# A change to a kernel

A Trainium2 kernel in raw Bass for eight cores. Each change is traced through the code before it is run; then its result is given, and at the end why.

## The inputs

From the reference program:

~~~python
D_MODEL = 1024
BATCH = 4
SEQ = 8192
DEPTH = 1
CHUNK = 64
Q_BLOCK = 128
EPS = 1e-6
DA_HEADS = 8
DA_HEAD_DIM = D_MODEL // DA_HEADS // 2
DA_V_DIM = 2 * DA_HEAD_DIM
ROPE_THETA = 500000.0
ROPE_DIM = DA_HEAD_DIM // 4
SG_WIDTH = D_MODEL
SG_GROUPS = 8
SG_GROUP_DIM = SG_WIDTH // SG_GROUPS
SG_WINDOW = 128
MEM_LEN = 256
XA_HEADS = 4
XA_HEAD_DIM = D_MODEL // XA_HEADS
D_FF = 4 * D_MODEL
N_BRANCH = 2
Q_COLS = DA_HEADS * 2 * DA_HEAD_DIM
K_COLS = DA_HEADS * 2 * DA_HEAD_DIM
V_COLS = DA_HEADS * DA_V_DIM
SG_COLS = 2 * SG_WIDTH
GATE_COLS = N_BRANCH * D_MODEL
D_IN = Q_COLS + K_COLS + V_COLS + SG_COLS + GATE_COLS
SPLITS = (Q_COLS, Q_COLS + K_COLS, Q_COLS + K_COLS + V_COLS, Q_COLS + K_COLS + V_COLS + SG_COLS)
kernel_name = "hybrid_diffattn_gmlp_gated_block"
def setup_inputs(seed: int = 0) -> dict:
    key = jax.random.key(seed)
    ks = jax.random.split(key, 32)
    f32 = jnp.float32
    def nrm(k, shape, scale):
        return jax.random.normal(k, shape, f32) * scale
    def gain(k, shape):
        return 1.0 + 0.02 * jax.random.normal(k, shape, f32)
    x = jax.random.normal(ks[0], (BATCH, SEQ, D_MODEL), f32)
    mem = jax.random.normal(ks[1], (BATCH, MEM_LEN, D_MODEL), f32)
    start = jax.random.randint(ks[2], (BATCH, 1), 0, 64, dtype=jnp.int32) * CHUNK
    positions = (start + jnp.arange(SEQ, dtype=jnp.int32)[None, :]).astype(jnp.int32)
    L = DEPTH
    return {
        "x": x,
        "mem": mem,
        "positions": positions,
        "g_mix": gain(ks[3], (L, D_MODEL)),
        "w_in": nrm(ks[4], (L, D_MODEL, D_IN), D_MODEL ** -0.5),
        "lam_q1": nrm(ks[5], (L, DA_HEAD_DIM), 0.1),
        "lam_k1": nrm(ks[6], (L, DA_HEAD_DIM), 0.1),
        "lam_q2": nrm(ks[7], (L, DA_HEAD_DIM), 0.1),
        "lam_k2": nrm(ks[8], (L, DA_HEAD_DIM), 0.1),
        "g_subln": gain(ks[9], (L, DA_V_DIM)),
        "sg_ln_g": gain(ks[10], (L, SG_WIDTH)),
        "sg_ln_b": nrm(ks[11], (L, SG_WIDTH), 0.02),
        "sg_w": nrm(ks[12], (L, SG_GROUPS, SG_WINDOW, SG_WINDOW), SG_WINDOW ** -0.5),
        "sg_b": 1.0 + nrm(ks[13], (L, SG_GROUPS, SG_WINDOW), 0.01),
        "w_branch_attn": nrm(ks[14], (L, V_COLS, D_MODEL), V_COLS ** -0.5),
        "w_branch_sg": nrm(ks[15], (L, SG_WIDTH, D_MODEL), SG_WIDTH ** -0.5),
        "w_out": nrm(ks[16], (L, D_MODEL, D_MODEL), D_MODEL ** -0.5),
        "g_xa": gain(ks[17], (L, D_MODEL)),
        "g_mem": gain(ks[18], (L, D_MODEL)),
        "w_xq": nrm(ks[19], (L, D_MODEL, D_MODEL), D_MODEL ** -0.5),
        "w_xkv": nrm(ks[20], (L, D_MODEL, 2 * D_MODEL), D_MODEL ** -0.5),
        "w_xo": nrm(ks[21], (L, D_MODEL, D_MODEL), D_MODEL ** -0.5),
        "g_ffn": gain(ks[22], (L, D_MODEL)),
        "w_ff1": nrm(ks[23], (L, D_MODEL, D_FF), D_MODEL ** -0.5),
        "w_ff2": nrm(ks[24], (L, D_FF, D_MODEL), D_FF ** -0.5),
        "g_final": gain(ks[25], (D_MODEL,)),
    }
~~~

## The kernel

This version passes the check below. Parts that the changes do not touch are left out, as marked.

~~~python
import math
from contextlib import ExitStack
import numpy as np
import ml_dtypes
import concourse.bass as bass
import concourse.mybir as mybir
from concourse.bass_utils import run_bass_kernel_spmd
F32 = mybir.dt.float32
BF = mybir.dt.bfloat16
I32 = mybir.dt.int32
AF = mybir.ActivationFunctionType
ALU = mybir.AluOpType
AX = mybir.AxisListType
D = 1024
S = 8192
NB = 64
NOWN = 32
NG = 8
# ... lines 19 to 32 left out
class Op:
    __slots__ = ("eng", "dma", "reads", "writes", "emit", "deps", "signal",
                 "tokval", "sem", "idx", "waits", "n_dma")
    def __init__(self, eng, dma, reads, writes, emit, sem=None, n_dma=1):
        self.eng = eng
        self.dma = dma
# ... lines 39 to 53 left out
class Prog:
# ... lines 55 to 58 left out
    def mark(self, name):
        if name not in self.marks:
            self.marks[name] = len(self.ops)
    def op(self, eng, emit, reads=(), writes=(), dma=False, sem=None, n_dma=1):
# ... lines 63 to 69 left out
        o = Op(eng, dma, reads, writes, emit, sem, n_dma)
# ... lines 71 to 73 left out
    def analyze(self):
# ... lines 75 to 95 left out
        for o in self.ops:
            per = {}
            for p in o.deps:
                if p.dma:
                    key = ("dma", p.sem)
                else:
                    key = p.eng
# ... lines 103 to 107 left out
            keep = {}
            lw = last_wait[o.eng]
# ... lines 110 to 117 left out
        for o in self.ops:
            if o.dma:
                key = ("dma", o.sem)
# ... lines 121 to 135 left out
                run[("dma", o.sem)] = o.tokval
        self.final = dict(cnt)
    def emit(self, nc):
# ... lines 139 to 141 left out
                keys.add(("dma", o.sem))
            elif o.signal:
                keys.add(o.eng)
        with ExitStack() as es:
# ... lines 146 to 154 left out
            def make(engname):
                myops = [o for o in self.ops if o.eng == engname]
                def body(e):
                    for o in myops:
                        for key, val in o.waits:
                            e.wait_ge(sems[key], val)
# ... lines 161 to 166 left out
                                i_.then_inc(sems[("dma", o.sem)], 16)
# ... lines 168 to 178 left out
def build_program():
# ... lines 180 to 182 left out
        return nc.dram_tensor(name, list(shape), dt, kind="ExternalInput").ap()
    xp = din("xp", [S, D])
    posd = din("posd", [S], I32)
    memd = din("memb", [256, D])
    wall = din("wall", [44, 128, 4096])
# ... lines 188 to 195 left out
    y = nc.dram_tensor("y", [NOWN * 128, D], F32, kind="ExternalOutput").ap()
    def dscr(name, shape, dt=BF):
        return nc.dram_tensor(name, list(shape), dt).ap()
    wb = dscr("wb", [48, 128, 4096])
# ... lines 200 to 203 left out
    Qd = dscr("Qd", [NG, 8, 128, 512])
    aTd = dscr("aTd", [NG, 128, 8, 512])
    nTd = dscr("nTd", [NG, 128, 4, 1024])
    cosD = dscr("cosD", [8, S], F32)
    sinD = dscr("sinD", [8, S], F32)
    with ExitStack() as es:
        def sb(name, shape, dt):
            return es.enter_context(nc.sbuf_tensor(name, list(shape), dt))
# ... lines 212 to 225 left out
        NWP = 4
        wp = [sb(f"wp{i}", [128, 8, 512], BF) for i in range(NWP)]
        b_wp = bufs("wp", NWP)
# ... lines 229 to 237 left out
        G = sb("G", [128, 8192], BF); b_G = bufs("G", 16)
# ... lines 239 to 262 left out
        hidT = gatesT
# ... lines 264 to 274 left out
        ps = es.enter_context(nc.psum_tensor("ps", [128, 8, 512], F32))
        psb = ps.bitcast(BF)
        b_ps = [Buf(f"ps{i}", excl=True) for i in range(8)]
# ... lines 278 to 283 left out
        def stat(name, n):
            c = smn["n"]
            smn["n"] += n
            assert smn["n"] <= 128
# ... lines 288 to 292 left out
        MVt, _ = stat("mv", 8)
# ... lines 294 to 299 left out
        DENt, _ = stat("den", 16)
        b_den = bufs("den", 4)
        RDX, _ = stat("rdx", 16)
        b_rdx = bufs("rdx", 4)
        def dma(eng, out, in_, rd, wr, sem):
            P.op(eng, lambda e: e.dma_start(out=out, in_=in_), reads=rd, writes=wr, dma=True, sem=sem)
        def mm(out, lhsT, rhs, start, stop, rd, wr):
            P.op("pe", lambda e: e.matmul(out, lhsT, rhs, start=start, stop=stop, skip_group_check=True),
                 reads=rd, writes=wr)
        def tr(out, in_, rd, wr):
            P.op("pe", lambda e: e.transpose(out, in_, ident), reads=list(rd) + [b_cb], writes=wr)
        def act(out, in_, func, rd, wr, **kw):
            P.op("act", lambda e: e.activation(out=out, in_=in_, func=func, **kw), reads=rd, writes=wr)
        def tt(out, a, b, op, rd, wr, eng="dve"):
            P.op(eng, lambda e: e.tensor_tensor(out=out, in0=a, in1=b, op=op), reads=rd, writes=wr)
        def ts(out, a, s1, s2, op0, op1, rd, wr):
            if op1 is None:
                P.op("dve", lambda e: e.tensor_scalar(out=out, in0=a, scalar1=s1, scalar2=None, op0=op0),
                     reads=rd, writes=wr)
            else:
                P.op("dve", lambda e: e.tensor_scalar(out=out, in0=a, scalar1=s1, scalar2=s2, op0=op0, op1=op1),
# ... lines 321 to 324 left out
        def copy(out, a, rd, wr, eng="dve"):
            P.op(eng, lambda e: e.tensor_copy(out, a), reads=rd, writes=wr)
        def memset(out, v, wr, rd=(), eng="dve"):
            P.op(eng, lambda e: e.memset(out, v), reads=rd, writes=wr)
        def rsqrt(out, in_, scale, eps, rd, wr):
            act(out, in_, AF.Ln, list(rd) + [b_cf], wr, scale=scale, bias=eps)
            act(out, out, AF.Exp, wr, wr, scale=-0.5)
        cast_bufs = {}
        cast_list = list(range(24, 28)) + list(range(20, 24)) + list(range(6, 14)) + list(range(14, 20))
        for i in range(4):
            cast_list += [28 + 2 * i, 29 + 2 * i, 36 + 2 * i, 37 + 2 * i]
        def emit_cast():
            if cast_list:
                mark = Buf("mark")
                P.ops[-1].writes.append(mark)
                n = cast_list.pop(0)
                cast_bufs[n] = Buf(f"cast{n}")
                dma("pool", wb[n], wall[n], [mark], [cast_bufs[n]], f"cast{len(cast_list) % 4}")
        b_wM = Buf("wM")
        b_wVW = Buf("wVW")
        def pan(w, kg, cg):
# ... lines 346 to 352 stand in the diff
        POST_PANELS = [win(6), win(7), win(8), win(9), win(10), win(11), win(12), win(13)]
        for cg in range(2):
            POST_PANELS += [pan(wb_ba, 0, cg), pan(wb_bs, 0, cg)]
        for wb_ in (wb_out, wM, wVW):
            POST_PANELS += [pan(wb_, 0, 0), pan(wb_, 0, 1)]
        for half in range(2):
            for cgl in range(4):
                cg = half * 4 + cgl
                POST_PANELS.append(pan(wb_ff1, 0, cg))
            for cg in range(2):
                for kgl in range(2):
# ... lines 364 to 373 stand in the diff
                    stage_panel(wst["loaded"])
# ... lines 375 to 398 stand in the diff
                return 4
            bst["n"] += 1
            return (4, 0, 1, 2, 3)[bst["n"] % 5]
        nst = {"nb": 0, "st": 0, "x": 0, "t": 0}
        def nxt(k, n):
            v = nst[k] % n
# ... lines 405 to 407 left out
        now = {"it": 0}
        def later(n, f):
            tasks.append((now["it"] + n, len(tasks), f))
        def run_tasks(upto=None):
            did = False
            while True:
                due = [t for t in tasks if upto is not None or t[0] <= now["it"]]
                if not due:
                    return did
                t = min(due, key=lambda z: z[0])
                tasks.remove(t)
                did = bool(t[2]()) or did
        def force(c):
            while not c["done"]:
                t = min(tasks, key=lambda z: z[0])
                tasks.remove(t)
                t[2]()
        def norm_chain(src, b_src, row, on_act, then=None, final=None):
# ... lines 426 to 441 left out
            def scale():
                dst = nb[n_][:] if final is None else src
                stt(dst, src, RS, vrep[row][:], ALU.mult, ALU.mult, list(b_src) + [b_rs, b_vrep[row]],
                    [b_nb[n_]] if final is None else b_src)
                c["done"] = True
                if then is not None:
                    then()
                if final is not None:
                    final()
            if on_act and flags["tail"]:
                stats()
                root()
                later(1, scale)
            elif on_act:
# ... lines 456 to 458 left out
                later(1, first)
                later(2, scale)
            else:
                stats()
                later(1, root)
                later(2, scale)
            return c
        def bn_block(src, b_src, st, b_st):
            P.op("dve", lambda e: e.bn_stats(st[:, 0:6], src[:, 0:512]), reads=b_src, writes=[b_st])
            P.op("dve", lambda e: e.bn_stats(st[:, 6:12], src[:, 512:1024]), reads=list(b_src) + [b_st], writes=[b_st])
        def transpose8(src, b_src, dst, b_dst, eng="dve"):
            bk = bbank()
            for kc in range(8):
                tr(psb[:, bk, kc * 128:(kc + 1) * 128], src[:, kc * 128:(kc + 1) * 128], b_src, [b_ps[bk]])
            if eng == "dve":
                copy(dst, psb[:, bk, :], [b_ps[bk]], b_dst)
            else:
                act(dst, psb[:, bk, :], AF.Copy, [b_ps[bk]], b_dst)
        def group(lhs, rhs, rd, n=8, out=None):
            bk = bbank()
            o = ps[:, bk, :] if out is None else out(bk)
            for kc in range(n):
                mm(o, lhs(kc), rhs(kc), kc == 0, kc == n - 1, rd(kc), [b_ps[bk]])
            return bk
        def load_x():
# ... lines 484 to 487 left out
            dma("sp", h[:, n % 4, :], xp[n * 128:(n + 1) * 128, :], [], [b_h[n % 4]], f"h{n % 4}")
# ... lines 489 to 493 left out
        def table_load(g):
            if g >= NG:
                return
            for t, d_, b_d, b_t, nm in ((cosT, cosD, b_cosD, b_cos, "cos"), (sinT, sinD, b_sinD, b_sin, "sin")):
                dma("sp", t[:], bass.AP(d_.tensor, g * 1024, [[0, 16], [S, 8], [1, 1024]]), [b_d], [b_t], nm)
        def rope_tile(second, bk, view, dst, b_dst):
            pv_ = ps[:, bk, :].rearrange("p (b t) -> p b t", t=128)
# ... lines 501 to 503 left out
            if not second:
                tt(v3(T[0]), pv_, cv, ALU.mult, [b_ps[bk], b_cos], [b_T[0]])
                tt(v3(T[1]), pv_, sv, ALU.mult, [b_ps[bk], b_sin], [b_T[1]])
            else:
                tt(v3(T[2]), pv_, sv, ALU.mult, [b_ps[bk], b_sin], [b_T[2]])
                tt(v3(T[3]), pv_, cv, ALU.mult, [b_ps[bk], b_cos], [b_T[3]])
# ... lines 510 to 514 left out
        def p1_body(g, nxt_pre):
            def T_(b):
# ... lines 517 to 520 left out
                transpose8(nb[n_], [b_nb[n_]], G[:, b * 1024:(b + 1) * 1024], b_G[2 * b:2 * b + 2])
                if b % 2 == 0:
                    dma("sp", nTd[g, :, b // 2, :], G[:, b * 1024:(b + 1) * 1024], b_G[2 * b:2 * b + 2],
# ... lines 524 to 526 left out
            def proj(b, s):
                return group(lambda kc: nT8[:, b, kc, :], lambda kc: wp[s][:, kc, :],
                             lambda kc: [b_wp[s]] + b_G[2 * b:2 * b + 2])
            def store(kind, half):
                t, b_t = kst[half] if kind == "k" else qst[half]
                for c in range(4):
                    r0 = (half * 4 + c) * 8
                    if kind == "k":
                        o = bass.AP(Kt.tensor, r0 * S + g * 1024, [[64 * S, 16], [S, 8], [1, 1024]])
                        b_o = b_Kt[g][half * 4 + c]
                    else:
                        o = bass.AP(Qd.tensor, g * 8 * 128 * 512 + r0 * 512, [[64 * 512, 16], [512, 8], [1, 512]])
                        b_o = b_Qd[g][half * 4 + c]
                    n = len(b_t) // 4
                    dma("sp", o, t[:, c, :], b_t[n * c:n * (c + 1)], [b_o], f"{kind}st{half}")
            def feature_unit(kind, half, s, c, th):
                if kind == "k":
                    t, b_t = kst[half]
                    b0, bs_ = th * 4, 1
                else:
                    t, b_t = qst[half]
                    b0, bs_ = 0, 2
                bk = group(lambda kc: wp[s][:, kc, c * 128:(c + 1) * 128],
                           lambda kc: nT8[:, b0:b0 + 4 * bs_:bs_, kc, :],
                           lambda kc: [b_wp[s]] + b_G[2 * b0:2 * b0 + 8 * bs_])
# ... lines 552 to 556 left out
                if half == 0 and c < 2:
                    rope_tile(c == 1, bk, lambda z: z[:].rearrange("p (b t) -> p b t", t=128)[:, b0:b0 + 4 * bs_:bs_, :],
                              dst, bd)
                else:
                    copy(dst(c), ps[:, bk, :], [b_ps[bk]], bd(c))
            T_(0)
            yield "item"
# ... lines 564 to 572 stand in the diff
                elif kind == "k":
                    units = [("k", c, th) for th in range(2) for c in range(4)]
                else:
                    units = [("q", c, 0) for c in range(4)]
                for j, (_, u, th) in enumerate(units):
                    if kind == "v":
                        t, b_t = vst[half]
                        bk = proj(u, s)
                        act(t[:, :, u, 0:128], ps[:, bk, :].rearrange("p (h e) -> p h e", e=128), AF.Copy,
                            [b_ps[bk]], b_t)
# ... lines 583 to 595 stand in the diff
                        yield "item"
                    hook(g)
                if kind == "v":
                    t, b_t = vst[half]
                    dma("sp", Vs[half * 4:half * 4 + 4, :, g * 8 * 129:(g + 1) * 8 * 129].rearrange("h p e -> p h e"),
                        t.rearrange("p h b e -> p h (b e)"), b_t, [b_Vs[g][half]], f"vst{half}")
                else:
                    store(kind, half)
            def go():
                flags["p1"] = g + 1
                kv_pump()
            later(9, go)
# ... lines 608 to 625 left out
        def xprep_pre():
# ... lines 627 to 631 left out
            def chains():
                for b in range(2):
                    xpc.append(norm_chain(h[:, b, :], [b_h[b]], 0, False))
            later(9, chains)
        def xprep_body(nxt_pre):
            for b in range(2):
# ... lines 638 to 640 left out
                yield "item"
# ... lines 642 to 644 left out
            for pn in range(4):
                s = take(XP_PANELS[pn])
                for c2 in range(2):
                    bk = bbank()
                    for cc in range(2):
                        ctl = c2 * 2 + cc
                        for kc in range(8):
                            mm(ps[:, bk, cc * 256:(cc + 1) * 256], wp[s][:, kc, ctl * 128:(ctl + 1) * 128],
                               nT[:, 0:2, kc, :], cc == 0 and kc == 0, kc == 7, [b_wp[s]] + b_nT[0:2], [b_ps[bk]])
# ... lines 654 to 659 stand in the diff
            transpose8(SV[:, 0:1024], b_S, WsT[:].rearrange("p g i -> p (g i)"), [b_WsT])
            yield "item"
            Mst = G[:].rearrange("p (k c) -> p k c", c=1024)
            wqT = AX_[:].rearrange("p (c d) -> p c d", d=1024)
            for pn in range(2):
                s = take(XP_PANELS[4 + pn])
                for hl in range(2):
                    hx = pn * 2 + hl
                    for cc in range(2):
                        c4 = hl * 2 + cc
                        bk = bbank()
                        for kc in range(8):
# ... lines 672 to 677 stand in the diff
                        for kk in range(2):
                            kc = k2 * 2 + kk
                            for cc in range(2):
                                c4 = hl * 2 + cc
                                mm(ps[:, bk, kk * 256:(kk + 1) * 256], wqT[:, c4, kc * 128:(kc + 1) * 128],
                                   kx[:, hx * 2 + cc, :], kk == 0 and cc == 0, cc == 1,
                                   b_A[2 * c4:2 * c4 + 2] + b_U, [b_ps[bk]])
                        copy(Mst[:, k2 * 2:k2 * 2 + 2, hx * 256:(hx + 1) * 256],
                             ps[:, bk, :].rearrange("p (k c) -> p k c", c=256), [b_ps[bk]], b_G[4 * k2:4 * k2 + 4])
                        yield "item"
                free_panel()
            for cg in range(2):
                dma("sp", wb[44 + cg].rearrange("p (k c) -> p k c", c=512), Mst[:, :, cg * 512:(cg + 1) * 512], b_G,
                    [b_wM], "wM")
            VWst = h.bitcast(BF)[:, :, :].rearrange("p a b -> p (a b)").rearrange("p (k c) -> p k c", c=1024)
            for pn in range(2):
                s = take(XP_PANELS[6 + pn])
                for hx in range(4):
                    for mb in range(2):
                        bk = bbank()
                        for cc in range(2):
# ... lines 699 to 704 stand in the diff
                dma("sp", wb[46 + cg].rearrange("p (k c) -> p k c", c=512), VWst[:, :, cg * 512:(cg + 1) * 512], b_h,
                    [b_wVW], "wVW")
            flags["xprep"] = True
            pump_panels()
        def post_pre(g):
            dma("sp", nT[:].rearrange("p b k t -> p b (k t)"), nTd[g], [b_nTd[g]], b_nT, "nTl")
        def post_body(g, nxt_pre):
            dma("sp", aT, aTd[g], [b_aTd[g]], b_A, "aTl")
            def feat(s, ctl, src, b_src):
                return group(lambda kc: wp[s][:, kc, ctl * 128:(ctl + 1) * 128], lambda kc: src(kc),
                             lambda kc: [b_wp[s]] + b_src(kc))
# ... lines 716 to 725 left out
            yield "solo"
            for cg in range(2):
                s = take(win(6 + cg))
                for ctl in range(4):
                    ct = cg * 4 + ctl
                    bk = feat(s, ctl, lambda kc: nT[:, :, kc, :], lambda kc: b_nT)
                    act(uT[:, ct, :], ps[:, bk, :], AF.Gelu_apprx_tanh, [b_ps[bk]], [b_U[ct]])
                free_panel()
                yield "item"
            for cg in range(2):
                s = take(win(8 + cg))
                for b in range(4):
                    bk = group(lambda kc: nT[:, b, kc, :], lambda kc: wp[s][:, kc, :], lambda kc: [b_wp[s], b_nT[b]])
                    act(h[:, b, cg * 512:(cg + 1) * 512], ps[:, bk, :], AF.Gelu_apprx_tanh, [b_ps[bk]], [b_h[b]])
# ... lines 740 to 746 left out
                free_panel()
                yield "item"
            for cg in range(4):
                s = take(win(10 + cg))
                for ctl in range(4):
                    ct = cg * 4 + ctl
                    bk = feat(s, ctl, lambda kc: nT[:, :, kc, :], lambda kc: b_nT)
                    act(gatesT[:, ct, :], ps[:, bk, :], AF.Sigmoid, [b_ps[bk]], [b_G[ct]])
# ... lines 755 to 758 left out
                free_panel()
                yield "item"
            yield "endsolo"
            for b in range(4):
                n_ = lnn[b]
                for hf in range(2):
                    bk = bbank()
                    mm(ps[:, bk, :], ones1[:], bs2[:, hf * 512:(hf + 1) * 512], True, False, [b_ones1, b_bs2],
                       [b_ps[bk]])
                    for gl in range(4):
                        gi = hf * 4 + gl
                        mm(ps[:, bk, gl * 128:(gl + 1) * 128], nb[n_][:, gi * 128:(gi + 1) * 128], WsT[:, gi, :],
                           False, gl == 3, [b_nb[n_], b_WsT], [b_ps[bk]])
                    tt(sgoT[:, hf * 4:hf * 4 + 4, b * 128:(b + 1) * 128],
                       ps[:, bk, :].rearrange("p (c t) -> p c t", t=128),
                       uT[:, hf * 4:hf * 4 + 4, b * 128:(b + 1) * 128], ALU.mult,
                       [b_ps[bk]] + b_U[hf * 4:hf * 4 + 4], b_S[hf * 4:hf * 4 + 4])
                    yield "item"
            for b in range(4):
                dma("sp", h[:, b, :], xp[(8 * g + 2 * b) * 128:(8 * g + 2 * b + 1) * 128, :], [], [b_h[b]], f"h{b}")
            for cg in range(2):
                sa = take(pan(wb_ba, 0, cg))
                ss = take(pan(wb_bs, 0, cg))
                for ctl in range(4):
                    ct = cg * 4 + ctl
                    ta_, tb_ = nxt("t", 4), nxt("t", 4)
                    bk = feat(sa, ctl, lambda kc: aT[:, kc, :], lambda kc: [b_A[kc]])
                    tt(T[ta_][:], ps[:, bk, :], gatesT[:, ct, :], ALU.mult, [b_ps[bk], b_G[ct]], [b_T[ta_]])
                    yield "item"
                    bk = feat(ss, ctl, lambda kc: sgoT[:, kc, :], lambda kc: [b_S[kc]])
                    tt(T[tb_][:], ps[:, bk, :], gatesT[:, 8 + ct, :], ALU.mult, [b_ps[bk], b_G[8 + ct]], [b_T[tb_]])
                    tt(mergedT[:, ct, :], T[ta_][:], T[tb_][:], ALU.add, [b_T[ta_], b_T[tb_]], [b_mT[ct]])
                    yield "item"
                free_panel(2)
            def resid(bk, b, cg):
                tt(h[:, b, cg * 512:(cg + 1) * 512], ps[:, bk, :], h[:, b, cg * 512:(cg + 1) * 512], ALU.add,
                   [b_ps[bk], b_h[b]], [b_h[b]])
            def tok_unit(s, b, cg, lhs, rd, row):
                bk = group(lambda kc: lhs(b, kc), lambda kc: wp[s][:, kc, :], lambda kc: [b_wp[s]] + rd(b, kc))
                resid(bk, b, cg)
                if cg == 1:
                    ch[b] = norm_chain(h[:, b, :], [b_h[b]], row, flags["tail"])
# ... lines 801 to 804 left out
            def softmax(b, cg, bk):
                for j in range(2):
                    hx = cg * 2 + j
                    act(Ph[:, b, hx * 256:(hx + 1) * 256], ps[:, bk, j * 256:(j + 1) * 256], AF.Exp, [b_ps[bk]],
                        [b_U[2 * b + cg], b_den[b]], scale=1.0 / 16.0, accum_out=DENt[:, b * 4 + hx:b * 4 + hx + 1])
            def softnorm(b):
                P.op("dve", lambda e: e.reciprocal(RDX[:, b * 4:b * 4 + 4], DENt[:, b * 4:b * 4 + 4]),
                     reads=[b_den[b]], writes=[b_rdx[b]])
                for hx in range(4):
                    ts(Ph[:, b, hx * 256:(hx + 1) * 256], Ph[:, b, hx * 256:(hx + 1) * 256],
                       RDX[:, b * 4 + hx:b * 4 + hx + 1], None, ALU.mult, None,
                       [b_U[2 * b + hx // 2], b_rdx[b]], [b_U[2 * b + hx // 2]])
            def Tp(b):
                transpose8(Ph[:, b, :], b_U[2 * b:2 * b + 2], AX_[:, b * 1024:(b + 1) * 1024], b_A[2 * b:2 * b + 2])
            def score_unit(s, b, cg):
                bk = group(lambda kc: nT[:, b, kc, :], lambda kc: wp[s][:, kc, :], lambda kc: [b_wp[s], b_nT[b]])
                softmax(b, cg, bk)
                if cg == 1:
                    later(1, lambda: softnorm(b))
            def relu_square(bk, dst, b_dst, view):
                t_ = nxt("t", 4)
                act(T[t_][:], ps[:, bk, :], AF.Relu, [b_ps[bk]], [b_T[t_]])
                tt(dst, view(T[t_]), view(T[t_]), ALU.mult, [b_T[t_]], b_dst)
            def blocks(s2, unit, tail_t):
                for b in range(4):
                    for cg in range(2):
                        unit(s2[cg], b, cg)
                        yield "item"
                    t = tail_t.get(b)
                    if t is not None:
                        t()
                        yield "item"
                free_panel(2)
            ch = {}
            s2 = [take(pan(wb_out, 0, cg)) for cg in range(2)]
            for z in blocks(s2, lambda s, b, cg: tok_unit(s, b, cg, lambda b, kc: mergedT[:, kc, b * 128:(b + 1) * 128],
                                                          lambda b, kc: [b_mT[kc]], 1),
                            {1: lambda: Tn(0), 2: lambda: Tn(1), 3: lambda: Tn(2)}):
                yield z
            s2 = [take(pan(wM, 0, cg)) for cg in range(2)]
            for z in blocks(s2, score_unit, {0: lambda: Tn(3), 1: lambda: Tp(0), 2: lambda: Tp(1), 3: lambda: Tp(2)}):
                yield z
            ch = {}
            s2 = [take(pan(wVW, 0, cg)) for cg in range(2)]
            for z in blocks(s2, lambda s, b, cg: tok_unit(s, b, cg, lambda b, kc: PTx[:, b, kc, :],
                                                          lambda b, kc: b_A[2 * b:2 * b + 2], 2),
                            {0: lambda: Tp(3), 1: lambda: Tn(0), 2: lambda: Tn(1), 3: lambda: Tn(2)}):
                yield z
            s = take(pan(wb_ff1, 0, 0))
            for b in range(4):
                if b == 2:
                    Tn(3)
                    yield "item"
                bk = bbank()
                for ctl in range(4):
                    for kc in range(8):
                        mm(ps[:, bk, ctl * 128:(ctl + 1) * 128], wp[s][:, kc, ctl * 128:(ctl + 1) * 128], nT[:, b, kc, :],
                           ctl == 0 and kc == 0, ctl == 3 and kc == 7, [b_wp[s], b_nT[b]], [b_ps[bk]])
                relu_square(bk, hidT[:, 0:4, b * 128:(b + 1) * 128], b_G[0:4],
                            lambda t: t[:].rearrange("p (c t) -> p c t", t=128))
                yield "item"
            free_panel()
            for half in range(2):
                for cgl in range(1 - half, 4):
                    cg = half * 4 + cgl
                    s = take(pan(wb_ff1, 0, cg))
                    for ctl in range(4):
                        ct = cgl * 4 + ctl
                        bk = feat(s, ctl, lambda kc: nT[:, :, kc, :], lambda kc: b_nT)
                        relu_square(bk, hidT[:, ct, :], [b_G[ct]], lambda t: t[:])
                        yield "item"
                    free_panel()
                if half == 1:
                    nxt_pre()
# ... lines 879 to 887 stand in the diff
                            norm_chain(h[:, b, :], [b_h[b]], 3, False, final=lambda r0=r0, b=b: dma(
                                "sp", y[r0:r0 + 128, :], h[:, b, :], [b_h[b]], [b_y], "yout"))
                        yield "item"
                    free_panel(2)
        b_Kt = [bufs(f"Kt{g}_", 8) for g in range(NG)]
        b_Vs = [bufs(f"Vs{g}_", 2) for g in range(NG)]
        b_Qd = [bufs(f"Qd{g}_", 8) for g in range(NG)]
        b_nTd = bufs("nTd", NG)
        b_aTd = bufs("aTd", NG)
# ... lines 897 to 899 left out
        for g in range(NG):
            for hd in range(8):
                for c in [g] + list(range(g)):
                    kvseq.append((g, hd, c))
        kvst = {"loaded": 0, "freed": 0, "qloaded": 0, "qfreed": 0}
        def kv_pump():
            while kvst["loaded"] < len(kvseq) and kvst["loaded"] < kvst["freed"] + NKV:
                g, hd, c = kvseq[kvst["loaded"]]
                if g >= flags["p1"]:
                    return
                if c == g:
# ... lines 911 to 914 left out
                    dma("sp", QTh[n % NQH][:], Qd[g, hd, :, :], b_Qd[g], [b_QTh[n % NQH]], f"qh{n % NQH}")
                s = kvst["loaded"] % NKV
                kvst["loaded"] += 1
                dma("sp", Kc[s][:], Kt[hd * 128:(hd + 1) * 128, c * 1024:(c + 1) * 1024], b_Kt[c],
                    [b_Kc[s]], f"kc{s}")
                dma("sp", Vc[s][:], Vs[hd, :, c * 8 * 129:(c + 1) * 8 * 129], [b_Vs[c][hd // 4]], [b_Vc[s]], f"vc{s}")
        def acc(qi, m):
            n = qi * 2 + m
# ... lines 923 to 929 stand in the diff
            ov = oraw[:].rearrange("p (q m) e -> p q m e", m=2)
            o0 = ov[:, :, 0, 0:128]
            o1 = ov[:, :, 1, 0:128]
            def f1():
                P.op("dve", lambda e: e.reciprocal(RDEN.rearrange("p (a o) -> p a o", o=1), oraw[:, :, 128:129]),
                     reads=b_oraw, writes=[b_rden])
                ts(LRt, RDEN.rearrange("p (q m) -> p m q", m=2)[:, 1, :], LAM, None, ALU.mult, None,
                   [b_rden, b_lams], [b_lr])
            def f2():
                tt(t32[:], o1, bcast(LRt, [[1, 4], [0, 128]]), ALU.mult, b_oraw + [b_lr], [b_t32], eng=eng)
            def f3():
                tt(o32[:], o0, bcast(RDEN, [[2, 4], [0, 128]]), ALU.mult, b_oraw + [b_rden], [b_o32], eng=eng)
            def f4():
                tt(o32[:], o32[:], t32[:], ALU.subtract, [b_o32, b_t32], [b_o32], eng=eng)
            def f5():
                tt(t32[:], o32[:], o32[:], ALU.mult, [b_o32], [b_t32], eng=eng)
# ... lines 946 to 952 left out
                    stt(abf[par][:, q, :], o32[:, q, :], RSA[:, q:q + 1], gsub[:], ALU.mult, ALU.mult,
                        [b_o32, b_rsa, b_gsub], [b_abf[par]])
            def f8():
                bk = bbank()
                for q in range(4):
                    tr(psb[:, bk, q * 128:(q + 1) * 128], abf[par][:, q, :], [b_abf[par]], [b_ps[bk]])
# ... lines 959 to 965 stand in the diff
        done = {"heads": 0}
        mids = []
        def att_stream():
            prev = None
            pi = 0
            npt = 0
            for g in range(NG):
                for hd in range(8):
                    while g >= flags["p1"]:
                        yield "wait"
                    chunks = [g] + list(range(g))
                    ntot = 8 * len(chunks)
                    for ci, c in enumerate(chunks):
                        kv_pump()
                        sl = pi // 4 % NKV
                        assert pi // 4 < kvst["loaded"]
                        qs = (g * 8 + hd) % NQH
                        for pr in range(4):
# ... lines 984 to 986 left out
                            for j in range(2):
                                kl = pr * 2 + j
                                for m in range(2):
                                    mm(ps[:, 2 * j + m, c0:512], Kc[sl][m * 64:(m + 1) * 64, kl * 128:(kl + 1) * 128],
                                       QTh[qs][m * 64:(m + 1) * 64, c0:512], True, True,
                                       [b_Kc[sl], b_QTh[qs]], [b_ps[2 * j + m]])
                            for j in range(2):
# ... lines 994 to 996 left out
                                act(PT[pb][:, :, c0:512], ps[:, 2 * j:2 * j + 2, c0:512], AF.Exp,
                                    [b_ps[2 * j], b_ps[2 * j + 1]], [b_PT[pb]], scale=0.125)
                                if ci == 0:
                                    if j == 0 and g < 3:
                                        memset(PT[pb][64:128, :, c0:c0 + 64], 0.0, [b_PT[pb]], [b_PT[pb]])
                                    else:
                                        mk = bcast(mask[:, 2 if j == 0 else pr % 2, :], [[0, 2], [1, 128]])
                                        tt(PT[pb][:, :, c0:c0 + 128], PT[pb][:, :, c0:c0 + 128], mk, ALU.mult,
                                           [b_PT[pb], b_mask], [b_PT[pb]], eng="dve" if g < 3 else "pool")
                                pair.append((kl, pb))
                            cur = (pair, sl, q0, ci == 0 and pr == 0, ci == len(chunks) - 1 and pr == 3, g, hd,
                                   pr == 3)
                            yield "mid"
                            if prev is not None:
# ... lines 1011 to 1013 left out
                            yield "item"
                    if hd == 7 and g + 1 >= flags["p1"]:
                        pv(prev)
                        prev = None
                        yield "item"
            if prev is not None:
                pv(prev)
                yield "item"
        def pv(it):
            pair, sl, q0, first, last, g, hd, endchunk = it
            for j, (kl, pb) in enumerate(pair):
                for qi in range(q0, 4):
                    for m in range(2):
                        bk, c = acc(qi, m)
                        st_ = first and j == 0 and (qi, m) in ((0, 0), (1, 1), (3, 0))
                        mm(ps[:, bk, c:c + 129], PT[pb][:, m, qi * 128:(qi + 1) * 128],
                           Vc[sl][:, kl * 129:(kl + 1) * 129], st_, last and j == 1,
                           [b_PT[pb], b_Vc[sl]], [b_ps[bk]])
            if endchunk:
                kvst["freed"] += 1
                if last:
                    kvst["qfreed"] += 1
                kv_pump()
            if last:
                finalize(g, hd)
# ... lines 1039 to 1050 stand in the diff
                t, b_t = slots[sl]
                tf = t.bitcast(F32)
                dma("sp", tf, wall[n][:, hf * 2048:(hf + 1) * 2048], [], b_t, f"stg{sl}")
                parts.append((hf, tf, b_t))
            def cast_panel():
                for hf, tf, b_t in parts:
                    copy(wp[s][:, hf * 4:hf * 4 + 4, :].rearrange("p k c -> p (k c)"), tf, b_t, [b_wp[s]])
# ... lines 1058 to 1065 stand in the diff
        dma("sp", vrep[0][:], bass.AP(vecs.tensor, 0, [[0, 128], [1, D]]), [], [b_vrep[0]], "vrc0")
        stage_panel(0)
        load_x()
        posi = T[0].bitcast(I32)
        dma("sp", posi[:], bass.AP(posd.tensor, 0, [[0, 8], [512, 16], [1, 512]]), [], [b_T[0]], "cst2")
        load_x()
        load_x()
# ... lines 1073 to 1104 left out
            tt(lamp[:, 1, :], lq[:, 2, :], lq[:, 3, :], ALU.mult, [b_oraw[0]], [b_oraw[0]])
            P.op("dve", lambda e: e.tensor_reduce(out=lams[:, 0:2], in_=lamp, axis=AX.X, op=ALU.add),
                 reads=[b_oraw[0]], writes=[b_lams])
            act(lams[:, 2:4], lams[:, 0:2], AF.Exp, [b_lams], [b_lams])
            tt(lams[:, 0:1], lams[:, 2:3], lams[:, 3:4], ALU.subtract, [b_lams], [b_lams])
            ts(lams[:, 3:4], lams[:, 0:1], 0.2, None, ALU.add, None, [b_lams], [b_lams])
        def vectors():
# ... lines 1112 to 1119 stand in the diff
        hooks = {1: first_unit, 2: lambda: allow(3), 4: rotary, 7: lambda: table_load(0),
                 10: lambda: unstage(2), 11: lambda: allow(4), 17: lambda: unstage(3), 18: lambda: allow(5),
                 36: lam_prep, 24: lambda: unstage(4), 25: lambda: allow(6), 32: lambda: unstage(5)}
        hst = {"n": 0}
        def allow(n):
            wst["allowed"] = n
            pump_panels()
        def hook(g):
            if g == 0:
                hst["n"] += 1
                f = hooks.pop(hst["n"], None)
                if f is not None:
# ... lines 1132 to 1138 stand in the diff
            kind, g = jobs[i]
            if kind == "p1":
                return lambda: p1_pre(g)
            if kind == "post":
                return lambda: post_pre(g)
            return xprep_pre
        def b_stream():
            for i, (kind, g) in enumerate(jobs):
                if kind == "p1":
                    body = p1_body(g, pre_of(i + 1))
                elif kind == "xp":
                    body = xprep_body(pre_of(i + 1))
                else:
                    while done["heads"] < 8 * (g + 1):
                        yield "wait"
                    body = post_body(g, pre_of(i + 1))
                for z in body:
                    yield z
        A_ = att_stream()
# ... lines 1158 to 1164 stand in the diff
            a_did = False
            if a_live and not solo:
                flags["dense"] = False
                z = next(A_, None)
                if z == "mid":
                    run_mid()
                    z = next(A_, None)
                if z is None:
                    a_live = False
                    flags["tail"] = True
                a_did = z == "item"
            flags["dense"] = solo or not a_did
# ... lines 1177 to 1179 left out
            while b_live:
                z = next(B_, None)
                if z is None:
                    b_live = False
                elif z == "solo":
                    solo = True
                    flags["dense"] = True
# ... lines 1187 to 1191 left out
        assert not tasks and not mids and done["heads"] == 64 and not cast_list and not hooks and not staged
# ... lines 1193 to 1196 left out
def own_blocks(hf):
    out = []
    for i in range(NOWN):
        if i % 2 == 0:
            out.append(2 * i + (0 if hf == 0 else 1))
        else:
            out.append(2 * i + (1 if hf == 0 else 0))
# ... lines 1204 to 1223 left out
def kernel(x, mem, positions, g_mix, w_in, lam_q1, lam_k1, lam_q2, lam_k2, g_subln,
# ... lines 1225 to 1238 left out
    def panels(w):
# ... lines 1240 to 1243 left out
    shared = {
        "wall": np.ascontiguousarray(np.concatenate([panels(w) for w in mats], axis=0)),
# ... lines 1246 to 1250 left out
    for c in range(8):
        b, hf = c // 2, c % 2
        ob = own_blocks(hf)
        owns.append(ob)
# ... lines 1255 to 1259 left out
        m["xp"] = np.ascontiguousarray(x[b][rows])
# ... lines 1261 to 1263 left out
        in_maps.append(m)
    res = run_bass_kernel_spmd(nc, in_maps, core_ids=list(range(8)))
# ... lines 1266 to 1272 left out
~~~

## The check

Each version is built for the chip and then run in the instruction-level simulator with its race detector on. The run must end, and the outputs must be finite and agree with the reference within bounds. A version can fail by a data race, a semaphore race, a deadlock, NaN or inf, wrong values, a read of memory that it has not written, or a refusal by the build. The simulator fills memory that was never written with NaN and refuses most reads of bytes that still belong to an earlier tile. The race detector takes semaphore waits and drains, with what follows from them, as order. Queue order serves between TensorE's matmuls and transposes, except in the row-tile case below; on another engine it does not order a compute instruction's write after an earlier compute instruction's read, whatever the distance. It also counts as data races, when nothing orders them, two engines on one PSUM bank and 32-partition quadrant, reads included; two matmuls from different row tiles of one tiling mode into one bank and quadrant; and two Pool instructions in which different Q7 cores both read or both write the same 16 partitions, the cores being counted from each operand's start partition. A wait on an engine's compute instruction covers its earlier compute instructions. Most reads of SBUF or PSUM bytes last written under another tensor's name are refused, padding included.

## Change 1, to the kernel above

~~~diff
--- before.py
+++ after.py
@@ -346,7 +346,10 @@
             return w[0] + kg * w[1] + cg
         def win(cg):
             return cg
-        P1_PANELS = [win(4), win(3), win(5), win(2), win(1), win(0)]
+        P1_ORDER = [(4, 3, 5, 2, 1, 0)] + [((4, 3, 1, 0, 5, 2), (5, 2, 1, 0, 4, 3))[g % 2] for g in range(1, NG)]
+        P1_LOADS = list(P1_ORDER[0])
+        for g in range(1, NG):
+            P1_LOADS += P1_ORDER[g][4:]
         XP_PANELS = [pan(wb_xkv, 0, 0), pan(wb_xkv, 0, 1), pan(wb_xkv, 0, 2),
                      pan(wb_xkv, 0, 3), pan(wb_xq, 0, 0), pan(wb_xq, 0, 1),
                      pan(wb_xo, 0, 0), pan(wb_xo, 0, 1)]
@@ -364,10 +367,13 @@
                     kg = half * 2 + kgl
                     POST_PANELS.append(pan(wb_ff2, kg, cg))
         panels = []
-        wst = {"loaded": 0, "taken": 0, "freed": 0, "allowed": 2}
+        wst = {"loaded": 0, "allowed": 2}
         staged = {}
+        free_slots = list(range(NWP))
+        resident = {}
+        taken = []
         def pump_panels():
-            while wst["loaded"] < len(panels) and wst["loaded"] < wst["freed"] + NWP:
+            while wst["loaded"] < len(panels) and free_slots:
                 if wst["loaded"] < 6:
                     if wst["loaded"] >= wst["allowed"]:
                         return
@@ -375,24 +381,25 @@
                     continue
                 n = panels[wst["loaded"]]
                 src_b = {44: b_wM, 45: b_wM, 46: b_wVW, 47: b_wVW}.get(n) or cast_bufs.get(n)
-                if src_b is None or n >= 44 and not flags["xprep"]:
+                if src_b is None or n >= 44 and not flags["xprep"] or n in resident:
                     return
-                s = wst["loaded"] % NWP
+                s = free_slots.pop(0)
+                resident[n] = s
                 wst["loaded"] += 1
                 dma("sp", wp[s][:].rearrange("p k c -> p (k c)"), wb[n], [src_b], [b_wp[s]], f"wp{s}")
         def take(want):
             pump_panels()
-            n = wst["taken"]
-            assert panels[n] == want and n < wst["loaded"]
-            while n in staged:
-                staged.pop(n)()
-            wst["taken"] += 1
-            return n % NWP
+            if want in staged:
+                staged.pop(want)()
+            taken.append(want)
+            return resident[want]
         def free_panel(n=1):
-            wst["freed"] += n
-            assert wst["freed"] <= wst["taken"]
+            for _ in range(n):
+                free_slots.append(resident.pop(taken.pop(0)))
             pump_panels()
-        flags = {"dense": True, "xprep": False, "p1": 0, "tail": False}
+        def keep_panel():
+            taken.pop(0)
+        flags = {"dense": True, "xprep": False, "p1": 0, "tail": False, "hold": False}
         bst = {"n": 0}
         def bbank():
             if not flags["dense"]:
@@ -564,9 +571,11 @@
             T_(1)
             yield "item"
             for pn in range(6):
-                s = take(P1_PANELS[pn])
-                kind = "vkvkqq"[pn]
-                half = (0, 1, 1, 0, 1, 0)[pn]
+                n = P1_ORDER[g][pn]
+                s = take(n)
+                kind = "qqkkvv"[n]
+                half = n % 2
+                keep = g < NG - 1 and (kind == "q" or pn >= (2 if g == 0 else 4))
                 if kind == "v":
                     memset(vst[half][0][:, :, :, 128:129], 1.0, vst[half][1])
                     units = [("v", b, 0) for b in range(8)]
@@ -583,13 +592,16 @@
                     else:
                         feature_unit(kind, half, s, u, th)
                     if j == len(units) - 1:
-                        if g > 0:
+                        if g > 0 and kind != "q":
                             emit_cast()
-                        free_panel()
+                        if keep:
+                            keep_panel()
+                        else:
+                            free_panel()
                         if pn == 3:
                             nxt_pre()
-                    if pn == 5 and j == 1:
-                        table_load(g + 1)
+                    if n == max((0, 2), key=P1_ORDER[g].index) and u == 1 and j >= len(units) - 4:
+                        later(8, lambda: table_load(g + 1))
                     yield "item"
                     if pn == 0 and u + 2 < 8:
                         T_(u + 2)
@@ -654,6 +666,8 @@
                     dst = (kx, vx)[pn // 2]
                     ct = (pn % 2) * 4 + c2 * 2
                     act(dst[:, ct:ct + 2, :], ps[:, bk, :].rearrange("p (c t) -> p c t", t=256), AF.Copy, [b_ps[bk]], b_U)
+                    if c2 == 1:
+                        emit_cast()
                     yield "item"
                 free_panel()
             nxt_pre()
@@ -672,6 +686,8 @@
                             tr(psb[:, bk, kc * 128:(kc + 1) * 128], wp[s][:, kc, c4 * 128:(c4 + 1) * 128],
                                [b_wp[s]], [b_ps[bk]])
                         copy(wqT[:, c4, :], psb[:, bk, :], [b_ps[bk]], b_A[2 * c4:2 * c4 + 2])
+                        if cc == 1:
+                            emit_cast()
                         yield "item"
                     for k2 in range(4):
                         bk = bbank()
@@ -699,6 +715,8 @@
                             mm(ps[:, bk, :], vx[:, hx * 2 + cc, mb * 128:(mb + 1) * 128], wp[s][:, hx * 2 + cc, :],
                                cc == 0, cc == 1, b_U + [b_wp[s]], [b_ps[bk]])
                         act(VWst[:, hx * 2 + mb, pn * 512:(pn + 1) * 512], ps[:, bk, :], AF.Copy, [b_ps[bk]], [b_h[hx]])
+                        if mb == 1 and hx % 2 == 1:
+                            emit_cast()
                         yield "item"
                 free_panel()
             for cg in range(2):
@@ -879,9 +897,14 @@
                 for cg in range(2):
                     s2 = [take(pan(wb_ff2, half * 2 + kgl, cg)) for kgl in range(2)]
                     for b in range(4):
-                        bk = group(lambda kc: hidT[:, kc, b * 128:(b + 1) * 128],
-                                   lambda kc: wp[s2[kc // 8]][:, kc % 8, :],
-                                   lambda kc: [b_wp[s2[kc // 8]], b_G[kc]], n=16)
+                        bk = bbank()
+                        for kc in range(16):
+                            mm(ps[:, bk, :], hidT[:, kc, b * 128:(b + 1) * 128], wp[s2[kc // 8]][:, kc % 8, :], kc == 0,
+                               kc == 15, [b_wp[s2[kc // 8]], b_G[kc]], [b_ps[bk]])
+                            if kc == 7 and g in (NG - 3, NG - 2):
+                                flags["hold"] = True
+                                yield "item"
+                                flags["hold"] = False
                         resid(bk, b, cg)
                         if half == 1 and cg == 1:
                             r0 = (g * 4 + b) * 128
@@ -923,7 +946,8 @@
             return 5 + n // 3, (n % 3) * 129
         def finalize(g, hd):
             par = hd % 2
-            eng = "dve" if g < 3 else "pool"
+            end = g == NG - 1 and hd == 7
+            eng = "dve" if end else "pool"
             copy(oraw[:, 0:3, :].rearrange("p a e -> p (a e)"), ps[:, 5, 0:387], [b_ps[5]], [b_oraw[0]])
             copy(oraw[:, 3:6, :].rearrange("p a e -> p (a e)"), ps[:, 6, 0:387], [b_ps[6]], [b_oraw[1]])
             copy(oraw[:, 6:8, :].rearrange("p a e -> p (a e)"), ps[:, 7, 0:258], [b_ps[7]], [b_oraw[2]])
@@ -959,7 +983,7 @@
                 copy(aTs[par][:], psb[:, bk, 0:512], [b_ps[bk]], [b_aTs[par]])
                 dma("sp", aTd[g, :, hd, :], aTs[par][:], [b_aTs[par]], [b_aTd[g]], f"ats{par}")
                 done["heads"] += 1
-            steps = ((1, 1, 1, 2, 2, 2, 3, 4, 6), (1, 4, 4, 5, 5, 7, 8, 9, 11))[g >= 3]
+            steps = (1, 1, 1, 2, 2, 3, 4, 5, 6) if g < 3 or end else (1, 4, 4, 5, 5, 7, 8, 9, 11)
             for n, f in zip(steps, (f1, f2, f3, f4, f5, f6, f6b, f7)):
                 later(n, f)
             mids.append((now["it"] + steps[-1], f8))
@@ -1039,12 +1063,14 @@
         slots = [(nT[:].rearrange("p b k t -> p (b k t)"), b_nT), (mflat, b_mT), (AX_[:], b_A), (SV2[:, 0:4096], b_S2)]
         order = [0, 1, 2, 3, 0, 1, 0, 1, 0, 1, 0, 1]
         def stage_panel(i):
-            n = P1_PANELS[i]
-            s = wst["loaded"] % NWP
+            n = P1_LOADS[i]
+            s = free_slots.pop(0)
+            resident[n] = s
             wst["loaded"] += 1
-            for j in sorted(staged):
+            for m in list(staged):
+                j = P1_LOADS.index(m)
                 if set(order[2 * i:2 * i + 2]) & set(order[2 * j:2 * j + 2]):
-                    staged.pop(j)()
+                    staged.pop(m)()
             parts = []
             for hf in range(2):
                 sl = order[2 * i + hf]
@@ -1058,8 +1084,9 @@
                 def back():
                     cast_bufs[n] = Buf(f"cast{n}")
                     dma("sp", wb[n], wp[s][:].rearrange("p k c -> p (k c)"), [b_wp[s]], [cast_bufs[n]], f"wst{s}")
-                later(3, back)
-            staged[i] = cast_panel
+                if i < 4:
+                    later(3 if i < 2 else 40, back)
+            staged[n] = cast_panel
         load_x()
         dma("sp", cf[:], cfd, [], [b_cf], "cst0")
         dma("sp", ident_t[:], cbd, [], [b_cb], "cst1")
@@ -1112,8 +1139,7 @@
             for vi, row in ((1, 1), (2, 2), (3, 3), (4, 5), (5, 6)):
                 dma("sp", vrep[vi][:], bass.AP(vecs.tensor, row * D, [[0, 128], [1, D]]), [], [b_vrep[vi]], f"vrc{vi}")
         def unstage(n):
-            if n in staged:
-                staged.pop(n)()
+            staged.pop(P1_LOADS[n], lambda: None)()
         def first_unit():
             unstage(1)
             small()
@@ -1132,7 +1158,10 @@
                     f()
         jobs = [("p1", g) for g in range(NG)] + [("xp", 0)] + [("post", g) for g in range(NG)]
         for kind, g in jobs:
-            panels.extend({"p1": P1_PANELS, "xp": XP_PANELS, "post": POST_PANELS}[kind])
+            if g == 0:
+                panels.extend({"p1": P1_LOADS, "xp": XP_PANELS, "post": []}[kind])
+            if kind == "post":
+                panels.extend(POST_PANELS)
         def pre_of(i):
             if i >= len(jobs):
                 return lambda: None
@@ -1158,7 +1187,7 @@
         B_ = b_stream()
         a_live, b_live, solo = True, True, False
         def run_mid():
-            if mids and mids[0][0] <= now["it"]:
+            if mids and mids[0][0] <= now["it"] and not flags["hold"]:
                 mids.pop(0)[1]()
         while a_live or b_live:
             now["it"] += 1
~~~

### Trace

1. Hunks in order.
 - Panel tables: `P1_ORDER`, `P1_LOADS`.
 - Slot bookkeeping: `free_slots`, `resident`, `taken` and `keep_panel` over the four `wp` tiles and `b_wp`. New flag `hold`.
 - p1 loop: order by `n`, keep or free, casts only for k and v, `table_load` delayed by 8.
 - xprep: three new `emit_cast` sites.
 - post ff2: group written out, with a yield at kc 7 for g 5 and 6.
 - finalize: engine pool for g < 3, dve for the last head; new `steps`.
 - Staging: write-back to `wb` only for i < 4, delayed 3 or 40.
 - `unstage`, the `panels` build, and `run_mid` gated by `hold`.

2. Panel order and slots. `P1_LOADS` is 4,3,5,2,1,0, then 4,3 / 5,2 / 4,3 ... ending 4,3 for g=7, 20 loads in all.
 - g=0: panels 4,3,5,2 take slots 0..3. Unit 8 frees panel 4 and unit 16 frees panel 3. `allow(5)` at hook 18 stages panel 1 in slot 0, and `allow(6)` at hook 25 stages panel 0 in slot 1. `keep` holds for pn >= 2, so 5,2,1,0 stay.
 - g=1 is (5,2,1,0,4,3): 5 is freed and 4 loads into slot 2; 2 is freed and 3 loads into slot 3. Residents end as 1,0,4,3.
 - g=2 is (4,3,1,0,5,2): the mirror image.
 - g=7: `keep` is false throughout. Freeing 5 and 2 loads 4 and 3; freeing 1,0,4,3 loads 24..27, the first xprep panels.
 Every `resident[want]` lookup is met.

3. Does `taken.pop(0)` release the wrong panel? In p1 each take is followed by one keep or one free. Pairs in post are taken together and released by `free_panel(2)`. The FIFO never holds a kept panel, because `keep_panel` pops it. Closed.

4. Write-back at +40: can slot contents change before `back` is recorded? Assume one B item per iteration, as the part of the loop shown suggests; its break lines are left out.
 - T_(0) and T_(1) take iterations 1 and 2. Units 1 to 6 are each followed by a T_ yield, so hook n for n >= 7 runs at n+9.
 - Panel 5 (i=2) is cast at hook 10, iteration 19, so its back is due at 59.
 - g=0 ends at 48. In g=1 unit 8 is at 64, and only then is panel 5 freed. 59 < 64.
 - Panel 2 (i=3) is cast at hook 17, iteration 26, due at 66. It is freed at unit 16 of g=1, iteration 72.
 - `force` could only run a task earlier, and `back` is queued after the cast copy.
 Panels 1 and 0 are never loaded from `wb` again: they stay resident to g=7, and `POST_PANELS` starts at 6. So wb[0] and wb[1] are not read. For 4 and 3 the delay is 3, well before the reload at g=1. The reload names `cast_bufs[n]` as its read, which orders it after the write-back.

5. Casts. `cast_list` holds 4+4+8+6+16 = 38. p1 gives 4 per group for g=1..7, 28. xprep gives 4 (c2==1), 4 (cc==1 over two pn and two hl) and 4 (mb==1, hx odd): 12. 40 >= 38, so the final `not cast_list` holds. Panels 24..27 and 20..23 are the first 8, done by g=2. 6..13 are numbers 9 to 16, also within p1. The ff casts finish in xprep before post takes them. `P.ops[-1].writes.append(mark)` now lands on ops whose writes are `b_U`, a slice of `b_A`, or `[b_h[hx]]`, all lists. Should `Op` alias the list, `b_U` would merely gain an extra dependency. Reuse of a `cast` semaphore every fourth cast rests on `analyze`, whose lines are left out.

6. Rotary tables. Rope is used by panels 0 and 2 at c 0 and 1. `max((0, 2), key=...index)` gives panel 0 for g=0 and odd g, panel 2 for even g >= 2. For panel 2 the units run th outer, so u==1 at j=1 and j=5; `j >= len(units) - 4` keeps only j=5, the last rope use. For panel 0 it is j=1. The load follows 8 iterations later. The earliest next rope use is panel 2 at pn 1 of an odd g, after two T_ yields and pn 0's 14 yields. From g=0, pn 5 j=1 leaves 2 more units and then those 16. The load is recorded before the first use and after the last, with `b_cos` and `b_sin` carrying the waits.

7. Order of p1 kinds. pn 0 is always a v panel (4 or 5) with 8 units, so all eight T_ blocks are in G before any k or q unit reads strided blocks. `half = n % 2` with "qqkkvv" reproduces the old mapping. For g >= 1, `nxt_pre()` at pn 3 is now followed by v and k panels instead of two q panels. At g=7 it is `xprep_pre`, whose first lines and the aliasing of `vst` and `kst` are left out. If `xprep_pre` filled bytes shared with those tiles, values could be lost. Nothing printed shows that, so it stays as residual risk.

8. Finalize for g < 3: steps are f1,f2,f3 +1, f4,f5 +2, f6 +3, f6b +4, f7 +5, f8 +6. With one chunk, heads are 4 items apart. Does the next head's f3, due T+5, overwrite `o32` before f7 of this head, also T+5? `min(..., key=z[0])` returns the first in the list on a tie, and f7 was appended at T, f3 at T+4. So f7 is recorded first. `t32`: f6 reads at +3, the next f2 writes at +5. `oraw`: readers are all recorded at +1, before the next copy. `abf[par]`: f8 at +6 precedes f7 two heads on at +13.
 Pool operands `t32`, `o32`, `oraw`, `RDEN` and `LRt` are SBUF, legal for GpSimd; PSUM is evacuated by `copy` on dve. The GPSIMD page warns that consecutive Pool instructions do not order different cores. Here every operand spans the same 128 partitions, so each core meets its own slice, and g >= 3 uses the same calls with buffer tracking.

9. The split ff2 group. At kc==7 the bank is half accumulated while A runs. With A producing items, `bbank` returns 4. Score matmuls use banks 0..3 and `acc` uses 5..7. The other user of bank 4 is f8 in `mids`, stopped by `not flags["hold"]`. Scheduled tasks are norm steps, DMAs and finalize arithmetic, none taking a bank.
 Could the group sit in banks 0..3 with A active? That needs `dense` at group start, hence A waiting, solo or dead. After all p1 jobs A cannot wait on `flags["p1"]`, solo ended earlier, and a dead A issues nothing. The Trainium skill's PSUM page says a first-matmul flag clears bits only in its own bank and quadrants, so matmuls in other banks leave bank 4's partial sum intact. The hold lasts one iteration, so a mid is delayed, never dropped.

10. Panels build. p1 and xp extend once at g==0; post extends at every g, including 0 via `[]` followed by `POST_PANELS`. `n in resident` stops a duplicate load, and `take` pumps again.

11. Weighing. No printed line yields a fault. The riskiest new access is the write-back read of `wp[s]` for panels 5 and 2, closed by 59 < 64 and 66 < 72 in `later(3 if i < 2 else 40, back)`. Next is the half-finished bank 4 group, closed by `not flags["hold"]`. What remains is the unseen aliasing near `xprep_pre`. The forecast is that the version should pass.

Verdict before the run: it passes the check (chance of passing: 82 in 100).

### Result

The version failed with a semaphore race.

~~~text
SemaphoreRace: Pool (I-57982) increments semaphore 103:s_d_cast0 from 128 to 144 and is not ordered after SP (I-60070)'s wait for it >= 128, which can be met by Pool (I-57951) (incremented it to 128) and also by this update: on hardware the wait may pass after either.
~~~

## Trying a fix

The message says Pool's increment of `s_d_cast0` to 144 is unordered after SP's wait for 128. Casts sharing that semaphore are four apart: the eighth is cast 30, the ninth cast 34. SP's wait likely counts every cast already recorded on it, for panel 21, loaded when xprep's pn 1 frees its slot. Cast 34, now emitted at pn 4's second `cc == 1`, waits only for `mark`, after work on panel 20. Before, all 38 casts preceded the first such load. The new xprep `emit_cast` sites set it off. An increment must follow the increments that a wait counted, so each cast should wait for the one four before it. Doing this in `emit_cast` mends all sites.

~~~diff
--- before.py
+++ after.py
@@ -331,4 +331,5 @@
             act(out, out, AF.Exp, wr, wr, scale=-0.5)
         cast_bufs = {}
+        cast_seq = []
         cast_list = list(range(24, 28)) + list(range(20, 24)) + list(range(6, 14)) + list(range(14, 20))
         for i in range(4):
@@ -340,5 +341,6 @@
                 n = cast_list.pop(0)
                 cast_bufs[n] = Buf(f"cast{n}")
-                dma("pool", wb[n], wall[n], [mark], [cast_bufs[n]], f"cast{len(cast_list) % 4}")
+                dma("pool", wb[n], wall[n], [mark] + cast_seq[-4:-3], [cast_bufs[n]], f"cast{len(cast_list) % 4}")
+                cast_seq.append(cast_bufs[n])
         b_wM = Buf("wM")
         b_wVW = Buf("wVW")
~~~

The slice `cast_seq[-4:-3]` is empty for the first four casts and then names the previous cast on the same semaphore, so Pool waits for its completion before the next increment. Every later increment then follows all those an SP wait counted. No semaphore or memory is added, and the waits point backwards only, so no cycle arises. What remains is a second fault that this one hid, for instance in the new orders of Pool work. Chance of passing: 83 in 100.

The patched version passed the check.

The run confirms that tying each cast to the one four earlier quiets this report and lets no second fault show; it was not run on a chip. "An increment must follow the increments that a wait counted" is too strict, as following the wait also serves. By the printed lines only casts 34 and 38 lack a tie, so the patch orders more than needed: it makes the p1 casts wait too. That SP's wait counts every cast recorded so far rests on `analyze`, whose lines are left out; the message's 128 agrees with it, since panel 21's own cast is only the second on that semaphore.

## Why change 1 failed

By the checker's rule an increment that a wait did not count is safe when ordered after the wait or after the increments counted. Before the change no cast was left to issue once panel 24's load was recorded, after 45 frees.

For this wait, likely only the checker objects: panel 25's load, earlier on SP, would wait for 112, and the next cast on that semaphore follows panel 25's use, so wb[21] had landed. If so, the patch supplies the order that the checker asks for and mends no stale read at this wait.

The trace in hindsight. Step 5 went wrong. It checked that the list empties, that panels are cast before use and what appending `mark` does to the lists, but it left the shared semaphores to unseen lines: "Reuse of a `cast` semaphore every fourth cast rests on `analyze`".

The printed code already showed the risk: `free_panel()` in xprep loads cast panels between the new `emit_cast()` calls. Setting the load of panel 21 beside the later cast of panel 41 would have shown an increment with no tie to the wait or to the casts it counted.

Step 11 ranked the `wp` write-back and bank 4 as the riskiest places and left the cast semaphores out, so its "No printed line yields a fault" is false too. The recounted figures hold: 20 loads, 40 cast sites, iterations 59, 64, 66 and 72. The patched version keeps all those cast sites.

To carry over. When a change moves DMAs that share a semaphore to a place where other queues already wait on it, list each wait value and check that every later increment is ordered after that wait or after the increments it counted, even if the data needed landed long before.
